# A change to a kernel

A Trainium2 kernel in raw Bass. Each change is traced through the code before it is run; then its result is given, and at the end why.

## The inputs

From the reference program:

~~~python
D_MODEL = 1024
BATCH = 1
SEQ = 512
DEPTH = 2
DEC_BATCH = 8
DEC_SEQ = 16
PAST_LEN = 256
CHUNK = 64
N_A = DEPTH // 2
N_B = DEPTH - N_A
HEAD_A = 64
H_A = D_MODEL // HEAD_A
LORA_DECAY = 64
LORA_AAA = 64
LORA_GATE = 128
HEAD_B = 64
H_B = D_MODEL // HEAD_B
D_B = H_B * HEAD_B
D_FF = -(-8 * D_MODEL // (3 * 256)) * 256
QBLK = 128
RMS_EPS = 1e-5
GN_EPS = 64e-5
SCALE = HEAD_B ** -0.5
F32 = jnp.float32
kernel_name = 'rwkv7_fox_yoco_stream_step'
_drawn_inputs = setup_inputs
def setup_inputs(seed: int = 0) -> dict:
    key = jax.random.key(seed)
    ks = iter(jax.random.split(key, 48))
    nrm = lambda shape, scale: scale * jax.random.normal(next(ks), shape, jnp.float32)
    uni = lambda shape, lo, hi: jax.random.uniform(next(ks), shape, jnp.float32, lo, hi)
    D = D_MODEL
    return {
        'x_prompt': nrm((BATCH, SEQ, D), 1.0),
        'x_sample': nrm((DEC_BATCH, DEC_SEQ, D), 1.0),
        'state_shift': nrm((N_A, DEC_BATCH, D), 1.0),
        'state_wkv': nrm((N_A, DEC_BATCH, H_A, HEAD_A, HEAD_A), 0.5),
        'cache_k': nrm((DEC_BATCH, PAST_LEN, H_B, HEAD_B), 1.0),
        'cache_v': nrm((DEC_BATCH, PAST_LEN, H_B, HEAD_B), 1.0),
        'cache_logf': jax.nn.log_sigmoid(uni((DEC_BATCH, PAST_LEN, H_B), 1.0, 4.0)),
        'ln1_g': 1.0 + nrm((DEPTH, D), 0.02),
        'ln2_g': 1.0 + nrm((DEPTH, D), 0.02),
        'w_gate': nrm((DEPTH, D, D_FF), D ** -0.5),
        'w_up': nrm((DEPTH, D, D_FF), D ** -0.5),
        'w_down': nrm((DEPTH, D_FF, D), D_FF ** -0.5),
        'mu': uni((N_A, 6, D), 0.0, 1.0),
        'w_r': nrm((N_A, D, D), D ** -0.5),
        'w_k': nrm((N_A, D, D), D ** -0.5),
        'w_v': nrm((N_A, D, D), D ** -0.5),
        'w_o': nrm((N_A, D, D), D ** -0.5),
        'w0': uni((N_A, D), -5.0, 1.0),
        'w1': nrm((N_A, D, LORA_DECAY), D ** -0.5),
        'w2': nrm((N_A, LORA_DECAY, D), 0.1 * LORA_DECAY ** -0.5),
        'a0': nrm((N_A, D), 0.5),
        'a1': nrm((N_A, D, LORA_AAA), D ** -0.5),
        'a2': nrm((N_A, LORA_AAA, D), 0.1 * LORA_AAA ** -0.5),
        'g1': nrm((N_A, D, LORA_GATE), D ** -0.5),
        'g2': nrm((N_A, LORA_GATE, D), LORA_GATE ** -0.5),
        'k_k': 0.85 + nrm((N_A, D), 0.02),
        'k_a': 1.0 + nrm((N_A, D), 0.02),
        'r_k': nrm((N_A, H_A, HEAD_A), 0.1),
        'lnx_g': 1.0 + nrm((N_A, D), 0.02),
        'lnx_b': nrm((N_A, D), 0.02),
        'kv_g': 1.0 + nrm((D,), 0.02),
        'w_kvf': nrm((D, 2 * D_B + H_B), D ** -0.5),
        'b_f': uni((H_B,), 1.0, 4.0),
        'w_q': nrm((N_B, D, D_B), D ** -0.5),
        'w_ob': nrm((N_B, D_B, D), D_B ** -0.5),
        'final_g': 1.0 + nrm((D,), 0.02),
    }
def setup_inputs(seed=0):
    import zlib
    import numpy as np
    out = dict(_drawn_inputs(seed))
    spreads = {}
    factors = {'ln2_g': 2.987,
     'w1': 8.0,
     'w2': 8.0,
     'k_k': 8.794,
     'k_a': 2.703,
     'lnx_g': 4.817,
     'lnx_b': 4.442,
     'kv_g': 2.771,
     'final_g': 8.655,
     'cache_k': 3.299,
     'cache_v': 2.954,
     'cache_logf': 8.0}
    for name, (base, spread) in spreads.items():
        noise = np.random.default_rng([zlib.crc32(name.encode()), seed]).standard_normal(out[name].shape)
        drawn = base * np.exp(spread * noise) if base else spread * noise
        out[name] = __import__('jax').numpy.asarray(drawn.astype(out[name].dtype))
    for name, factor in factors.items():
        out[name] = (out[name] * factor).astype(out[name].dtype)
    return out
~~~

## The kernel

This version passes the check below. Parts that the changes do not touch are left out, as marked.

~~~python
import numpy as np
D = 1024
P = 128
NF = D // P
TP = 512
NS = 8
TS = 16
T = TP + NS * TS
HALF = T // 2
NT = T // P
NPT = TP // P
HD = 64
# ... lines 13 to 33 left out
def tables():
# ... lines 35 to 51 left out
    keep = np.ones(T)
# ... lines 53 to 67 left out
def chunk_stream():
# ... lines 69 to 72 left out
    def ffn(layer):
        out, at = [], 0
# ... lines 75 to 84 left out
def build(nc, src, dst):
# ... lines 86 to 88 left out
    MUL, ADD, SUB, MAX = ALU.mult, ALU.add, ALU.subtract, ALU.max
# ... lines 90 to 116 left out
    r_t = fixed("r_t", [NF, T])
# ... lines 118 to 159 left out
    gram = rec("gram", [2, 2, NT, 4, P])
    sig_w = rec("sig_w", [T])
    gate_a = rec("gate_a", [T])
    c_sum = rec("c_sum", [T])
    c_mid = rec("c_mid", [T])
# ... lines 165 to 182 left out
    ra = rec("ra", [2, 2, T])
    assert rec.at <= rings_at
# ... lines 185 to 188 left out
    s_from = ring0("s_from", [2, NS * TS])
    inv_n = ring0("inv_n", [NT, P])
    inv_t = in_ring(2 * slot_size - 4 * 2 * NT * P)("inv_t", [2, NT, 2, P])
    bk_tok = in_ring(4 * slot_size - 4 * 2 * NT * P)("bk_tok", [2, NT, 2, P])
    off = in_ring(4 * slot_size + 4 * 2 * NT * P)("off", [2, NT, HD])
    merge_tab = in_ring(4 * slot_size + 4 * 2 * NT * P + 4 * 2 * NT * HD)("merge_tab", [TABLE_W - MERGE_AT])
    packed = in_ring(4 * slot_size + 4 * 2 * NT * P + 4 * 2 * NT * HD + 4 * (TABLE_W - MERGE_AT))
    inv_f = packed("inv_f", [NT, 2, HD])
    gram_f = packed("gram_f", [2, NT, HD])
# ... lines 198 to 210 left out
    key_decay = fox("key_decay", [2, 2, TP])
    past_decay = fox("past_decay", [2, PAST + P])
    prob2 = fox("prob2", [2, TP])
# ... lines 214 to 222 left out
    prob0 = ring3("prob0", [2, TP])
    prob1 = ring3("prob1", [2, TP])
    ring5 = in_ring(5 * slot_size)
    prob_t = ring5("prob_t", [2, 2, TP])
    prob3 = Space(low_wa_at, rkv_at)("prob3", [2, TP])
    probs = (prob0, prob1, prob2, prob3)
    decay_prompt = nc.dram_tensor("decay_prompt", (NH, TP), F32, kind="Internal").ap()
    decay_rows = nc.dram_tensor("decay_rows", (NH * TS, P), F32, kind="Internal").ap()
    ps = nc.alloc_psum_tensor("ps", [P, 8, 512], F32)
    def tab(name, rows=P):
        lo, hi = TABLE[name]
        if lo >= MERGE_AT:
            return merge_tab[0:rows, lo - MERGE_AT:hi - MERGE_AT]
        return table[0:rows, lo:hi]
# ... lines 237 to 239 left out
    ident = tab("ident")
# ... lines 241 to 245 left out
    def S(name):
        if name not in semaphores:
            semaphores[name] = nc.alloc_semaphore(name)
        return semaphores[name]
# ... lines 250 to 252 left out
    def take(key, bank, width=1):
        waits = sorted({owner[b] for b in range(bank, bank + width) if owner[b] is not None})
        place[key] = (bank, uses[bank], waits)
        uses[bank] += 1
        for b in range(bank, bank + width):
            owner[b] = (bank, uses[bank])
# ... lines 259 to 264 left out
    def filled(eng, key):
        bank, n, _ = place[key]
        eng.wait_ge(bank_filled[bank], n + 1)
        return bank
# ... lines 269 to 283 left out
    C_R, C_L, C_K, C_V, C_O = (first_of[w] for w in ("w_r", "w_lora", "w_k", "w_v", "w_o"))
# ... lines 285 to 287 left out
    def lin_plan(c, n=4):
        flipped = C_KV <= c < C_F
        for q in range(n):
            take(("lin", c, q), (c + flipped) % 2 * 4 + q)
    RING_SLOT, RING_BEFORE, RING_LOADS = {}, {}, {}
    newest, loads = [None, None], [0, 0]
    for c in range(len(stream)):
        if c != C_L:
            at = (c + (C_K <= c < C_O)) % 2
            loads[at] += 1
            RING_SLOT[c], RING_BEFORE[c], RING_LOADS[c] = at, newest[at], loads[at]
            newest[at] = c
    MIXES = (("r", 0), ("w", 1), ("a", 4), ("g", 5), ("k", 2), ("v", 3))
    SAMPLE = NT - 1
    HALF_STATES = NS // 2 * HD
    PARTS = range(2)
    R_OF, A_OF = 0, 1
    def slot(t):
        return (t + 1) % NT
    def part_slots(part, n):
        if part:
            return 3, NT
        return (0 if n < SAMPLE_LEVELS else 1), 3
    def rms_plan(j, c):
        take(("rms", j), 2 if c % 2 and c != C_KV else 6, 2)
    def ffn_plan(l):
        for part, tiles in enumerate(FFT):
# ... lines 315 to 318 left out
            for mc in range(D // CW):
                for q in range(4):
                    take(("down", l, part, mc, q), (mc % 2) * 4 + q)
    take(("rms", 0), 6, 2)
    for c in range(C_R, C_L):
        if c - C_R >= 2:
            take(("low", c - C_R - 2), c % 2 * 4 + 2, 2)
        lin_plan(c)
    take(("low", 2), 2, 2)
    for c in range(C_K, C_V):
        lin_plan(c)
    for c in range(C_V, C_O):
        lin_plan(c, 3)
        if c == C_V:
            take(("zw", 0), 2, 2)
            take(("za", 0), 6, 2)
        if c == C_V + 1:
            take(("ss", 0), 6, 2)
    ROUNDS = range(NF + 2)
    PHASES = [("off", 0), ("add", 0)] + [(ph, n) for n in range(1, len(LEVELS)) for ph in ("inv", "off", "add")]
    SLOTS = len(PHASES)
    STEPS = {k: [] for k in range(SLOTS)}
# ... lines 341 to 357 stand in the diff
        for k in range(SLOTS if i < NF else LAST_SLOTS):
            if tile_of(i):
                phase, n = PHASES[k]
                for part in PARTS:
                    if phase == "add":
                        for hh in range(2):
                            take(("add", i, part, hh, n), 2 * part + hh)
                    else:
                        take((phase, i, part, n), 2 * part + (phase == "off"))
            if tile_of(i + 1) and k == 0:
                take(("zw", i + 1), 4, 2)
                take(("za", i + 1), 6, 2)
            if tile_of(i) and k == 1:
                take(("bk_tok", i, 0), 4)
                take(("bk_tok", i, 1), 5)
# ... lines 373 to 379 stand in the diff
                        take(("y", i - 1, n), 5)
                        take(("state", i - 1, n), 6)
                    elif step in ("pre", "u"):
                        take((step, i - 1, n), 4)
                    elif step == "s_state":
                        for g, bank in enumerate((4, 7)):
                            take(("s_state", i - 1, g), bank)
                    else:
# ... lines 388 to 394 stand in the diff
            if i == NF and k in LAST_OUTPUT_AT:
                take(LAST_OUTPUT_AT[k], 0, 2)
            if i == NF and k in (3, 11):
                for q in range(2):
                    take(("lin", C_O, q if k == 3 else 2 + q), 2 + q if k == 3 else q)
    for q in range(4):
        if q == 2:
            take(("y_t", NF - 1), 6, 2)
        take(("lin", C_O + 1, q), 4 + q)
    for c in range(C_O + 2, C_O + 4):
        for q in range(4):
            take(("lin", c, q), (c + 1) % 2 * 4 + q)
# ... lines 407 to 413 left out
    take(("f",), 6, 2)
# ... lines 415 to 417 left out
    UNITS = []
    for g in range(NF):
        left = {"p": iter(range(NPT - 1, -1, -1)), "s": iter(range(2))}
        UNITS += [(kind, g, next(left[kind])) for kind in KINDS.get(g, "pspspp")]
    NU = len(UNITS)
# ... lines 423 to 432 left out
    def o_t_at(i):
        return i - 6 if 6 <= i < NU + 6 and is_sample(i - 6) else None
# ... lines 435 to 437 left out
    for i in range(NU + 6):
        if i < NU:
            take(("score", i), i % 2 * 2, 1 if is_sample(i) else 2)
        if 3 <= i < NU + 3:
            take(("prob", i - 3), *prob_banks(i - 3))
        if 4 <= i < NU + 4 and out_key(i - 4) not in place:
            take(out_key(i - 4), 7 if is_sample(i - 4) else 6)
        if o_t_at(i) is not None:
            take(("o_t", o_t_at(i)), 3)
# ... lines 447 to 449 left out
    take(("rms", 4), 6, 2)
# ... lines 451 to 456 left out
    class Chain:
        def __init__(self, eng, name):
            self.eng, self.sem, self.n = eng, S(name), 0
        def mark(self, ins):
            ins.then_inc(self.sem, 1)
            self.n += 1
        def wait(self):
            self.eng.wait_ge(self.sem, self.n)
        def __call__(self, ins):
            self.mark(ins)
            self.wait()
# ... lines 468 to 630 left out
        before = [u for u in USERS[:use[user]] if x_of(u)[0] is x_of(user)[0]]
# ... lines 632 to 687 left out
    def dve_square_sum(dve, j, k0, k1, sq, tmp):
        for k in range(max(1, k0), k1):
# ... lines 690 to 692 left out
            dve.tensor_tensor(tmp[:, :], sq[:, 0, :] if k == 1 else tmp[:, :], sq[:, k % 2, :], ADD).then_inc(S("summed"), 1)
# ... lines 694 to 875 left out
    def act_first(act, chain):
# ... lines 877 to 920 left out
        for n in range(D // CW):
# ... lines 922 to 929 left out
            elif n == 2:
                for k in range(SLOTS):
# ... lines 932 to 955 left out
    def pool_first(pool, chain):
# ... lines 957 to 959 left out
        for k in range(SLOTS):
            pool_prepare(pool, 0, k, chain)
    def dve_first(dve, chain):
# ... lines 963 to 965 left out
        dve.tensor_scalar(one_minus_mu[:, :, :], vec[:, mu0:mu0 + 6, :], -1.0, 1.0, MUL, ADD).then_inc(S("one_minus_mu_made"), 1)
# ... lines 967 to 969 left out
        for k in range(NF + 2):
            if k < NF:
                dve.scalar_tensor_tensor(xn[:, k, :, 1:], by_streams(h[:, k, :]), col("ln1_0", k), by_streams(rms_inv0[:, :]), MUL, MUL)
                dve.scalar_tensor_tensor(xn[:, k, 1:NG - NS, 0], h[:, k, TS - 1:TP - 1:TS], col("ln1_0", k),
                                         rms_inv0[:, TS - 1:TP - 1:TS], MUL, MUL).then_inc(S("normed"), 1)
# ... lines 975 to 993 left out
        dve.tensor_scalar(low_g[:, :], low_g[:, :], 0.5, 0.5, MUL, ADD).then_inc(S("low_g_made"), 1)
        dve.wait_ge(S("tables_in"), 16 * 2)
        chain(dve.tensor_scalar(half_w0a0[:, :, :], vec[:, VECTORS.index("w0"):VECTORS.index("w0") + 2, :], 0.5, None, MUL))
        chain(dve.tensor_scalar(one_minus_ka[:, :], vec[:, VECTORS.index("k_a"), :], -1.0, 1.0, MUL, ADD))
        for hh in range(2):
            chain(dve.tensor_scalar(rk_heads[:, :, hh], vec[:, VECTORS.index("r_k"), :], tab("head")[:, hh:hh + 1], None, MUL))
# ... lines 1000 to 1012 left out
        for k in range(7, SLOTS):
            dve_prepare(dve, 0, k, chain)
    def dve_mix(dve, mi, k):
        e = NF * mi + k
        dve.wait_ge(S("kept"), e + 1)
        dve.scalar_tensor_tensor(by_streams(mix_at(e)), xn[:, k, :, 0:TS], col(f"mu{MIXES[mi][1]}", k), by_streams(mix_at(e)),
                                 MUL, ADD).then_inc(S("mixed"), 1)
# ... lines 1020 to 1030 left out
    def act_token_groups(act, c, n):
        for q in range(3):
            bank = filled(act, ("lin", c, q))
            nt = min(2, NT - 2 * q)
# ... lines 1035 to 1066 left out
    def score(f, hh, u, which):
        return gram[:, f % 2, hh, slot(u), ("ab", "br", "kr", "ka").index(which), :]
    def v_of(f, n, hh):
        return v_tok[:, n, f * P + hh * HD:f * P + (hh + 1) * HD]
    def pe_rec(pe, i):
        for k in range(SLOTS):
# ... lines 1073 to 1078 left out
                pe_logits(pe, i + 1)
            if tile_of(i) and k in (1, 2):
                pe_key_tokens(pe, i, k)
            if tile_of(i + 1) and k == 1:
                pe_norms(pe, i + 1)
            if tile_of(i - 1) and not states_first:
# ... lines 1085 to 1091 stand in the diff
    def pe_last_round(pe):
        f = NF - 1
        for k in range(LAST_SLOTS):
            pe_states(pe, f, k)
            if 3 <= k < 9:
                pe_part(pe, C_O, "o", (k - 3,), (0, 1))
            if k in LAST_OUTPUT_AT:
                step, of = LAST_OUTPUT_AT[k]
                pe_output(pe, of, step)
# ... lines 1101 to 1124 left out
    def pe_norms(pe, f):
        pe.wait_ge(S("kk_squared"), f + 1)
        bank = claim(pe, ("ss", f))
        for b in range(2):
            mm = pe.matmul(ps[:, bank + b, 0:HALF], tab("head_ones"), e_neg[:, b * HALF:(b + 1) * HALF], start=True, stop=True)
        fill(mm, ("ss", f))
    def pe_grams(pe, f, u):
# ... lines 1132 to 1134 left out
        pe.wait_ge(S("r_made"), 2 * f + (1 if u < NPT - 1 else 2))
        at = slice(u * P, (u + 1) * P)
        banks = [claim(pe, ("gram", f, 0, u))]
        if f == 0 and u:
            pe_filler(pe, banks[0], 2)
        banks.append(claim(pe, ("gram", f, 1, u)))
        for hh, bank in enumerate(banks):
            rows = slice(hh * HD, (hh + 1) * HD)
            pe.matmul(ps[:, bank, 0:P], ra[rows, f % 2, A_OF, at], bk[rows, 0, at], start=True, stop=True)
        for hh, bank in enumerate(banks):
            rows = slice(hh * HD, (hh + 1) * HD)
            pe.matmul(ps[:, bank, P:2 * P], bk[rows, 0, at], ra[rows, f % 2, R_OF, at], start=True, stop=True)
        for hh, bank in enumerate(banks):
            rows = slice(hh * HD, (hh + 1) * HD)
            mm = pe.matmul(ps[:, bank, 2 * P:4 * P].rearrange("p (a t) -> p a t", a=2), bk[rows, 1, at],
                           ra[rows, f % 2, :, at], start=True, stop=True)
            fill(mm, ("gram", f, hh, u))
    def pe_key_tokens(pe, f, k):
        for j in ((0, 1) if k == 1 else (2,)):
            bank = claim(pe, ("bk_tok", f, j))
            for n in range(2 * j, min(2 * j + 2, NT)):
                for q in range(2):
                    at = (n % 2 * 2 + q) * P
                    mm = pe.transpose(ps[:, bank, at:at + P], bk[:, q, n * P:(n + 1) * P], ident)
            fill(mm, ("bk_tok", f, j))
    def pe_bonus(pe, f):
        pe.wait_ge(S("rk_made"), f + 1)
        bank = claim(pe, ("bonus", f))
        for t in range(NT):
# ... lines 1164 to 1166 left out
    def pe_merge(pe, f, k):
        phase, n = PHASES[k]
        m = LEVELS[n]
        for part in PARTS:
# ... lines 1171 to 1180 left out
            elif phase == "off":
                if n == 0:
                    for u in range(u0, u1):
                        for hh in range(2):
                            emptied(pe, ("gram", f, hh, (u + NT - 1) % NT))
# ... lines 1186 to 1192 left out
                for u in range(u0, u1):
                    for hh in range(2):
                        if n in PACKED:
                            a = gram_f[:, hh, u, :]
                        else:
                            a = gram[:, f % 2, hh, u, 0, 0:P:2] if n == 0 else gram[:, f % 2, hh, u, 0, 0:HD]
# ... lines 1199 to 1202 left out
            else:
# ... lines 1204 to 1211 left out
                for u in range(u0, u1):
                    for hh, bank in enumerate(banks):
                        rows = slice(hh * HD, (hh + 1) * HD)
                        mm = pe.matmul(ps[:, bank, (u - u0) * HD:(u - u0 + 1) * HD], inv_n[rows, u, :] if n else tab("even")[rows],
# ... lines 1216 to 1218 left out
    def pe_states(pe, f, k):
        b = f % 2
        if k == 3:
# ... lines 1222 to 1224 left out
            for j in range(3):
                emptied(pe, ("bk_tok", f, j))
            pe.wait_ge(S("state_zeroed"), f + 1)
            pe.wait_ge(S("state_s_in"), 16 * (f + 1))
        for step, n in STEPS[k]:
            ts = slice(n * P, (n + 1) * P)
            if step == "pre":
# ... lines 1232 to 1234 left out
                pe.matmul(ps[:, bank, 0:P], ra[:, b, A_OF, ts], state_p[:, :, :], start=True, stop=False)
# ... lines 1236 to 1238 left out
            elif step == "u":
# ... lines 1240 to 1244 left out
            elif step == "out":
                in_y, in_state = claim(pe, ("y", f, n)), claim(pe, ("state", f, n))
                pe.matmul(ps[:, in_y, 0:P], ra[:, b, R_OF, ts], state_p[:, :, :], start=True, stop=False)
                for hh in range(2):
                    pe.matmul(ps[:, in_y, hh * HD:(hh + 1) * HD], score(f, hh, n, "kr"), v_of(f, n, hh), start=False, stop=False)
                pe.matmul(ps[:, in_state, 0:P], bk_tok[:, b, n, 1, :], v_tok[:, n, f * P:(f + 1) * P], start=True, stop=False)
                emptied(pe, ("u", f, n))
                mm = pe.matmul(ps[:, in_state, 0:P], bk_tok[:, b, n, 0, :], u_tok[:, :, :], start=False, stop=True)
# ... lines 1253 to 1256 left out
            elif step == "s_from":
                bank = claim(pe, ("s_from", f))
                for s in range(NS):
                    for hh in range(2):
                        rows = slice(hh * HD, (hh + 1) * HD)
                        mm = pe.matmul(ps[rows, bank, s * 2 * TS:(s + 1) * 2 * TS].rearrange("p (q t) -> p q t", q=2), state_s[rows, s, :],
                                       ra[rows, b, :, TP + s * TS:TP + (s + 1) * TS], start=True, stop=True)
                fill(mm, ("s_from", f))
            elif step == "s_pre":
                emptied(pe, ("s_from", f))
                bank = claim(pe, ("s_pre", f))
                pe.matmul(ps[:, bank, 0:P], s_from[:, A_OF, :], ident, start=True, stop=False)
                for hh in range(2):
                    mm = pe.matmul(ps[:, bank, hh * HD:(hh + 1) * HD], score(f, hh, SAMPLE, "ka"), v_of(f, SAMPLE, hh), start=False, stop=hh == 1)
                fill(mm, ("s_pre", f))
            elif step == "s_u":
                emptied(pe, ("s_pre", f))
                bank = claim(pe, ("s_u", f))
# ... lines 1275 to 1277 left out
                fill(mm, ("s_u", f))
            elif step == "s_out":
                emptied(pe, ("s_u", f))
                bank = claim(pe, ("s_out", f))
                pe.matmul(ps[:, bank, 0:P], s_from[:, R_OF, :], ident, start=True, stop=False)
# ... lines 1283 to 1286 left out
                fill(mm, ("s_out", f))
            else:
                banks = [claim(pe, ("s_state", f, g)) for g in range(2)]
                pe.wait_ge(S("spread_made"), f + 1)
                pe.wait_ge(S("v_spread_made"), f + 1)
                for q in range(2):
                    for g, bank in enumerate(banks):
                        rows = slice(g * HD, (g + 1) * HD)
                        for hh in range(2):
                            out = ps[hh * HD:(hh + 1) * HD, bank, 0:HALF_STATES].rearrange("p (s i) -> p s i", s=NS // 2)
                            mm = pe.matmul(out, bk_tok[rows, b, SAMPLE, q, hh * HD:(hh + 1) * HD], spread[rows, q, hh, :, :],
                                           start=q == 0, stop=q == 1)
                        if q:
                            fill(mm, ("s_state", f, g))
    def bonus_v(f):
        return s_v[:, :] if f < NF - 2 else bk[:, 1, :]
    def pe_output(pe, f, step):
        if step == "y_t":
            pe.wait_ge(S("y_normed"), f + 1)
            bank = claim(pe, ("y_t", f))
            for t in range(NT):
                mm = pe.transpose(flat_pair(bank)[:, t * P:(t + 1) * P], k_t[:, f, t * P:(t + 1) * P], ident)
            fill(mm, ("y_t", f))
        elif step == "sv_t":
            pe.wait_ge(S("sv_made"), f + 1)
            bank = claim(pe, ("sv_t", f))
            for t in range(NT):
                mm = pe.transpose(flat_pair(bank)[:, t * P:(t + 1) * P], bonus_v(f)[:, t * P:(t + 1) * P], ident)
            fill(mm, ("sv_t", f))
        else:
            pe.wait_ge(S("low_g2_in"), 16 * (f + 1))
            bank = claim(pe, ("zg", f))
            for b in range(2):
                mm = pe.matmul(ps[:, bank + b, 0:HALF], low_g2[:, f % 3, :], low_g[:, b * HALF:(b + 1) * HALF], start=True, stop=True)
# ... lines 1321 to 1326 stand in the diff
                act_sigmoids(act, i + 1)
            if tile_of(i) and k in (1, 3):
                act_key_tokens(act, i, k)
            if tile_of(i - 2) and k == 2:
# ... lines 1331 to 1338 stand in the diff
                act_prepare(act, i + 1, k, chain)
            if tile_of(i - 2) and k == 16:
                act_scaled(act, i - 2)
            if i == NF - 1 and k == SLOTS - 4:
                filled(act, ("s_state", NF - 2, 1))
# ... lines 1344 to 1349 stand in the diff
        act.wait_ge(S("y_centred"), f + 1)
        act.activation(r_t[:, f, :], k_t[:, f, :], ACT.Square).then_inc(S("y_squared"), 1)
    def act_last_round(act, chain):
        f, done = NF - 1, NF - 2
        act_x_hi(act, "o", NF - 3, r_t[:, NF - 3, :], emptied_at("zg", NF - 3))
        for k in range(1, LAST_SLOTS):
            if k == LAST_SLOTS - 1:
                make_hi(act, C_O + 1)
            if k == 1:
                bank = filled(act, ("zg", f))
                read(act.activation(halves(ra[:, 0, 0, :]), pair_of(bank), ACT.Copy), ("zg", f))
# ... lines 1361 to 1367 left out
            elif k == 11:
                act_x_hi(act, "o", done, r_t[:, done, :], emptied_at("zg", done))
        act_square(act, f)
        act_roots(act, NF, f, chain)
        act_x_hi(act, "o", f, r_t[:, f, :], (S("last_output_made"), 1))
    def act_key_tokens(act, f, k):
        for j in ((0, 1) if k == 1 else (2,)):
            bank = filled(act, ("bk_tok", f, j))
            nt = min(2, NT - 2 * j)
            read(act.activation(bk_tok[:, f % 2, 2 * j:2 * j + nt, :, :],
                                ps[:, bank, 0:2 * nt * P].rearrange("p (t q n) -> p t q n", t=nt, q=2), ACT.Copy), ("bk_tok", f, j))
    def act_bonus(act, f):
        bank = filled(act, ("bonus", f))
        if f >= 3:
            act.wait_ge(S("sv_made"), f - 2)
        read(act.activation(bonus[:, f % 3, :, :], ps[:, bank, 0:2 * NT].rearrange("p (t h) -> p t h", h=2), ACT.Copy), ("bonus", f))
    def act_scaled(act, f):
        act.wait_ge(S("var_made"), f + 1)
        bank = filled(act, ("y_t", f))
        read(act.activation(r_t[:, f, :], flat_pair(bank), ACT.Identity, scale=col("lnx_g", f), bias=col("lnx_b", f)), ("y_t", f))
    def act_sigmoids(act, f):
        if f:
            act.wait_ge(S("sums_made"), f)
            act.wait_ge(S("k_made"), f)
# ... lines 1392 to 1399 stand in the diff
        if tile_of(f):
            emptied(act, ("ss", f))
            chain.mark(act.activation(tmp_q[:, :], tmp_q[:, :], ACT.Ln, scale=float(2 ** 24)))
        chain.wait()
        if done is not None and tile_of(done):
            act.activation(stats[:, 1, :], stats[:, 1, :], ACT.Exp, scale=-0.5).then_inc(S("std_made"), 1)
        if tile_of(f):
            act.activation(tmp_q[:, :], tmp_q[:, :], ACT.Exp, scale=-0.5, bias=tab("log_shift")).then_inc(S("kk_root"), 1)
    def act_seeds(act, f):
        act.activation(inv_t[:, f % 2, :, :, 0:P:2].rearrange("p u h c -> p (u h) c"),
                       ident[:, 0:P:2].unsqueeze(1).broadcast_to([P, 2 * NT, HD]), ACT.Copy).then_inc(S("inv_seeded"), 1)
    def act_blocks(act, f, k):
# ... lines 1412 to 1428 left out
        elif phase == "off" and n + 1 in PACKED:
# ... lines 1430 to 1433 left out
            else:
                for hh in range(2):
                    for u in range(NT):
                        emptied(act, ("gram", f, hh, u))
            act.activation(gram_f[:, :, :, :].rearrange("p h u (b c) -> p (h u) b c", c=m),
                           gram[:, f % 2, :, :, 0, :].rearrange("p h u (b c) -> p (h u) b c", c=2 * m)[:, :, :, 0:m], ACT.Copy) \
               .then_inc(S("gram_packed"), 1)
    def act_states(act, f, k):
        for step, n in STEPS[k]:
            if step == "u":
# ... lines 1444 to 1447 left out
            elif step == "out":
                bank = filled(act, ("y", f, n))
                read(act.activation(k_t[:, f, n * P:(n + 1) * P], ps[:, bank, 0:P], ACT.Copy), ("y", f, n))
            elif step == "s_from":
                bank = filled(act, ("s_from", f))
                if f:
                    filled(act, ("s_out", f - 1))
                read(act.activation(s_from[:, :, :].rearrange("p q (s t) -> p q s t", s=NS),
                                    ps[:, bank, 0:2 * NS * TS].rearrange("p (s q t) -> p q s t", s=NS, q=2), ACT.Copy), ("s_from", f))
            elif step == "s_u":
                bank = filled(act, ("s_u", f))
                if f:
                    act.wait_ge(S("spread_made"), f)
                read(act.activation(su_tok[:, :, :], ps[:, bank, 0:P].rearrange("p (h i) -> p h i", h=2), ACT.Copy), ("s_u", f))
            elif step == "s_out":
# ... lines 1463 to 1469 stand in the diff
            act.activation(c_mid[:, :], c_mid[:, :], ACT.Exp, scale=-GAMMA)
            act.activation(c_sum[:, :], c_sum[:, :], ACT.Exp, scale=-GAMMA)
            act.activation(decays[:, f % 3, :], decays[:, f % 3, :], ACT.Exp, scale=-GAMMA).then_inc(S("decays_made"), 1)
    def pool_rec(pool, i, chain):
        for k in range(SLOTS):
# ... lines 1475 to 1480 left out
            if tile_of(i - 1) and k == 6:
                f = i - 1
                if f:
                    filled(pool, ("s_state", f - 1, 1))
                if f >= 2:
                    filled(pool, ("sv_t", f - 2))
                pool.tensor_tensor(spread[:, 1, :, :, :],
                                   v_tok[:, SAMPLE, f * P:(f + 1) * P].rearrange("p (h i) -> p h i", h=2).unsqueeze(2)
                                   .broadcast_to([P, 2, NS // 2, HD]),
# ... lines 1490 to 1496 stand in the diff
                pool.tensor_tensor(state_s[:, :, :], state_s[:, :, :], decays[:, f % 3, NPT:].unsqueeze(2).broadcast_to([P, NS, HD]), MUL) \
                    .then_inc(S("state_s_made"), 1)
            if tile_of(i) and k == 8:
                pool.wait_ge(S("k_decayed"), i + 1)
                pool.tensor_tensor(k_t[:, i, :], r_t[:, i, :], k_t[:, i, :], MUL).then_inc(S("rk_made"), 1)
    def stream_of_row():
        a = tab("stream")
# ... lines 1504 to 1510 left out
    def pool_prepare(pool, f, k, chain):
        if k == 5:
            pool.wait_ge(S("kk_root"), f + 1)
            pool.tensor_tensor(kk[:, :], kk[:, :], tmp_q[:, :], MUL).then_inc(S("kk_normed"), 1)
        elif k == 7:
            pool.wait_ge(S("kk_normed"), f + 1)
            pool.wait_ge(S("gate_a_made"), f + 1)
            pool.tensor_tensor(tmp_q[:, :], kk[:, :], gate_a[:, :], MUL).then_inc(S("kk_a_made"), 1)
# ... lines 1519 to 1534 stand in the diff
                dve_merge(dve, i, k)
            if tile_of(i + 1) and k == 0:
                dve_keys(dve, i + 1)
            if tile_of(i + 1) and k == 1:
                dve_halve(dve, i + 1, chain)
            if tile_of(i + 1) and k == 2:
                dve_norms(dve, i + 1)
            if tile_of(i - 2):
                if k == 0:
                    dve_sums(dve, i - 2, chain)
                elif k == 1:
# ... lines 1546 to 1563 stand in the diff
            dve_x_lo(dve, "o", k, r_t[:, k, :])
        for k in range(LAST_SLOTS):
            if k == 0:
                make_lo(dve, C_O)
                dve_sums(dve, done, chain)
                small(0)
# ... lines 1570 to 1572 left out
            elif k == 2:
                small(2)
                dve_bonus(dve, done)
# ... lines 1576 to 1583 left out
            elif k in (8, 9):
                dve_output(dve, done, k - 8)
                if k == 9:
                    dve_bonus(dve, f)
            elif k == 11:
                emptied(dve, ("zg", f))
                bank = filled(dve, ("sv_t", f))
                read(dve.scalar_tensor_tensor(ra[:, 0, 1, :], flat_pair(bank), col("lnx_b", f), ra[:, 0, 0, :], ADD, MUL), ("sv_t", f))
# ... lines 1592 to 1600 left out
        read(dve.scalar_tensor_tensor(r_t[:, f, :], flat_pair(bank), col("lnx_g", f), ra[:, 0, 0, :], MUL, MUL), ("y_t", f))
        emptied(dve, ("y_t", f))
        dve.tensor_tensor(r_t[:, f, :], r_t[:, f, :], ra[:, 0, 1, :], ADD).then_inc(S("last_output_made"), 1)
        small(f)
    def dve_variance(dve, f):
        dve.wait_ge(S("y_squared"), f + 1)
        dve.tensor_reduce(stats[:, 1, :], r_t[:, f, :].rearrange("p (g i) -> p g i", i=HD), AX.X, ADD).then_inc(S("var_made"), 1)
    def dve_normed(dve, f):
        groups = k_t[:, f, :].rearrange("p (g i) -> p g i", i=HD)
        dve.wait_ge(S("std_made"), f + 1)
        dve.tensor_tensor(groups, groups, stats[:, 1, :].unsqueeze(2).broadcast_to([P, 2 * NT, HD]), MUL).then_inc(S("y_normed"), 1)
# ... lines 1612 to 1620 left out
    def dve_halve(dve, f, chain):
        emptied(dve, ("zw", f))
        chain.mark(dve.tensor_scalar(sig_w[:, :], sig_w[:, :], 0.5, 0.5, MUL, ADD))
        emptied(dve, ("za", f))
        dve.tensor_scalar(gate_a[:, :], gate_a[:, :], 0.5, 0.5, MUL, ADD).then_inc(S("gate_a_made"), 1)
    def gram_masks(name):
        a = tab(name)
        return bass.AP(a.tensor, a.offset, [list(a.ap[0]), [P, 2], [P, 2], [1, P]])
    def dve_grams(dve, f, u):
        if f >= 2:
            filled(dve, ("y", f - 2, NPT - 1))
        for hh in range(2):
            key = ("gram", f, hh, u)
            bank = filled(dve, key)
            read(dve.tensor_tensor(gram[:, f % 2, hh, slot(u), :, :].rearrange("p (k q) t -> p k q t", k=2),
# ... lines 1636 to 1664 stand in the diff
            dve.scalar_tensor_tensor(ra[:, f % 2, A_OF, :], kk[:, :], -1.0, c_sum[:, :], MUL, MUL).then_inc(S("a_made"), 1)
    def dve_merge(dve, f, k):
        phase, n = PHASES[k]
        m = LEVELS[n]
        for part in PARTS:
            u0, u1 = part_slots(part, n)
            if phase == "off":
# ... lines 1672 to 1675 left out
                lm = tab("level")[:, 64 * n:64 * (n + 1)].unsqueeze(1).broadcast_to([P, u1 - u0, 64])
                read(dve.tensor_tensor(off[:, n % 2, u0:u1, :], ps[:, bank, 0:(u1 - u0) * 64].rearrange("p (u c) -> p u c", c=64),
                                       lm, MUL), key)
            else:
                if n == 1:
                    dve.wait_ge(S("inv_seeded"), f + 1)
                for hh in range(2):
# ... lines 1683 to 1690 left out
                    read(dve.tensor_tensor(z, before, ps[:, bank, 0:(u1 - u0) * 64].rearrange("p (u b c) -> p u b c", u=u1 - u0, c=m),
                                           ADD), key)
    def dve_states(dve, f, k, chain):
        for step, n in STEPS[k]:
            if step == "pre":
# ... lines 1696 to 1703 left out
                chain.mark(dve.tensor_scalar(state_d[:, :, :], state_p[:, :, :], decays[:, f % 3, n:n + 1], None, MUL))
            elif step == "out":
                bank = filled(dve, ("state", f, n))
                chain.wait()
                filled(dve, ("y", f, n))
                for hh in range(2):
                    rows = slice(hh * HD, (hh + 1) * HD)
                    ins = dve.scalar_tensor_tensor(state_p[rows, hh, :], ps[rows, bank, rows], decays[rows, f % 3, n:n + 1],
                                                   state_d[rows, hh, :], MUL, ADD)
                read(ins, ("state", f, n))
            elif step == "s_pre":
                bank = filled(dve, ("s_pre", f))
                read(dve.tensor_copy(su_pre[:, :, :], ps[:, bank, 0:P].rearrange("p (h i) -> p h i", h=2)), ("s_pre", f))
            elif step == "s_state":
                for g in range(2):
                    bank = filled(dve, ("s_state", f, g))
                    half = state_s[:, g * NS // 2:(g + 1) * NS // 2, :]
                    read(dve.tensor_tensor(half, half, ps[:, bank, 0:HALF_STATES].rearrange("p (s i) -> p s i", s=NS // 2), ADD),
                         ("s_state", f, g))
        if k == 8:
            emptied(dve, ("s_u", f))
            if f:
                filled(dve, ("s_state", f - 1, 1))
# ... lines 1727 to 1730 left out
    def dve_sums(dve, f, chain):
        for n in range(NPT):
            emptied(dve, ("y", f, n))
        emptied(dve, ("s_out", f))
        chain.mark(dve.tensor_reduce(stats[:, 0, :], k_t[:, f, :].rearrange("p (g i) -> p g i", i=HD), AX.X, ADD))
    def dve_centre(dve, f, chain):
        groups = k_t[:, f, :].rearrange("p (g i) -> p g i", i=HD)
        chain.wait()
        dve.scalar_tensor_tensor(groups, stats[:, 0, :].unsqueeze(2).broadcast_to([P, 2 * NT, HD]), -1.0 / HD, groups, MUL, ADD) \
           .then_inc(S("y_centred"), 1)
    def dve_bonus(dve, f):
        emptied(dve, ("bonus", f))
        if f < NF - 2:
            filled(dve, ("s_state", f + 1, 1))
        elif f == NF - 2:
            filled(dve, ("bk_tok", NF - 1, 2))
        else:
            filled(dve, ("sv_t", f - 1))
        dve.tensor_tensor(bonus_v(f).rearrange("p (t h i) -> p t h i", t=NT, h=2),
                          v_tok[:, :, f * P:(f + 1) * P].rearrange("p t (h i) -> p t h i", h=2),
                          bonus[:, f % 3, :, :].unsqueeze(3).broadcast_to([P, NT, 2, HD]), MUL).then_inc(S("sv_made"), 1)
    def dve_output(dve, f, step):
        out_f = r_t[:, f, :]
        if step == 0:
            emptied(dve, ("y_t", f))
            bank = filled(dve, ("sv_t", f))
            read(dve.tensor_tensor(out_f, out_f, flat_pair(bank), ADD), ("sv_t", f))
        elif step == 1:
            emptied(dve, ("sv_t", f))
            bank = filled(dve, ("zg", f))
            read(dve.tensor_tensor(halves(out_f), halves(out_f), pair_of(bank), MUL), ("zg", f))
    def pe_fox(pe):
# ... lines 1763 to 1766 left out
            pe_tokens(pe, c, "kv")
        pe_pair(pe, ("f",), C_F, P, "kv")
        for c in range(C_Q, C_Q + 4):
            pe_features(pe, c, "q")
        for i in range(NU + 6):
            if i < NU:
# ... lines 1773 to 1786 stand in the diff
        if kind == "s":
            pe.wait_ge(S(f"past_k{a % 2}_in"), 16 * (a // 2 + 1))
            pe.wait_ge(S("q_stream_made"), a + 1)
            for keys, of in ((slice(0, PAST), past_k[:, a % 2, :, :]), (slice(PAST, PAST + P), key_t[:, :, TP:T])):
                for f4 in range(4):
                    f = 4 * n + f4
                    mm = pe.matmul(ps[32 * f4:32 * f4 + 32, bank, keys], q_stream[:, a, f, :], of[:, f, :], start=True, stop=True)
        else:
            keys = (n + 1) * P
            for hh in range(2):
                rows = slice(hh * HD, (hh + 1) * HD)
                mm = pe.matmul(ps[:, bank + hh, 0:keys], query_t[rows, a, n * P:(n + 1) * P], key_t[rows, a, 0:keys], start=True, stop=True)
        fill(mm, ("score", i))
    def pe_prob_t(pe, i):
# ... lines 1801 to 1804 left out
        for hh in range(1 if is_sample(i) else 2):
            for b in range(keys):
                at = ps[:, bank + hh, b * P:(b + 1) * P] if wide else ps[:, bank, (hh * keys + b) * P:(hh * keys + b + 1) * P]
                mm = pe.transpose(at, probs[i % 4][:, hh, b * P:(b + 1) * P], ident)
        fill(mm, key)
    def pe_out(pe, i):
        kind, a, n = UNITS[i]
        key = out_key(i)
        bank = claim(pe, key) if kind == "s" or n == NPT - 1 else place[key][0]
        emptied(pe, ("prob", i))
        if kind == "s":
            pe.wait_ge(S(f"past_v{a % 2}_in"), 16 * (a // 2 + 1))
            for b in range(3):
                for f4 in range(4):
                    f = 4 * n + f4
                    v = past_v[:, a % 2, b, f * P:(f + 1) * P] if b < 2 else v_tok[:, SAMPLE, f * P:(f + 1) * P]
                    mm = pe.matmul(ps[32 * f4:32 * f4 + 32, bank, 0:P], prob_t[:, i % 2, 0, b * P + 32 * f4:b * P + 32 * f4 + 32], v,
                                   start=b == 0, stop=b == 2)
        else:
            for b in range(n + 1):
                for hh in range(2):
                    out = ps[hh * HD:(hh + 1) * HD, bank, n * P:(n + 1) * P]
                    mm = pe.matmul(out, v_tok[:, b, a * P + hh * HD:a * P + (hh + 1) * HD], prob_t[:, i % 2, hh, b * P:(b + 1) * P],
                                   start=b == 0, stop=b == n)
        if kind == "s" or n == 0:
            fill(mm, key)
        else:
            mm.then_inc(S("pv_done"), 1)
    def out_done(i):
# ... lines 1834 to 1836 left out
        return S("pv_done"), (NPT - 1) * a + NPT - n
    def act_fox(act, chain):
# ... lines 1839 to 1859 left out
        for i in range(NU + 6):
            if 3 <= i < NU + 3:
# ... lines 1862 to 1870 left out
            if i < NU:
# ... lines 1872 to 1880 left out
            if 0 <= j < NU:
# ... lines 1882 to 1887 left out
                elif n == 0:
                    key = out_key(j)
                    bank = filled(act, key)
                    read(act.activation(query_t[:, a, 0:TP], ps[:, bank, :], ACT.Copy), key)
            j = o_t_at(i)
            if j is not None:
# ... lines 1894 to 1896 left out
                for pp in range(2):
                    rows = slice(pp * HD, (pp + 1) * HD)
                    v = ps[rows, bank, 0:P].rearrange("p (f c) -> p f c", f=4)[:, :, pp * TS:(pp + 1) * TS]
                    ins = act.activation(query_t[rows, 4 * half:4 * half + 4, TP + s * TS:TP + (s + 1) * TS], v, ACT.Copy)
# ... lines 1901 to 1904 left out
    def dve_fox(dve, chain):
# ... lines 1906 to 1921 left out
        read(dve.tensor_scalar(halves(logf[:, :]), pair_of(bank, 2 * NH), b_f[0:2 * NH, :], None, ADD), ("f",))
# ... lines 1923 to 1928 left out
        dve.tensor_scalar(log_u[:, :], log_e[:, :], 1.0, None, ADD).then_inc(S("f_u_made"), 1)
        dve.wait_ge(S("f_ln_made"), 1)
        chain(dve.tensor_scalar(log_u[:, :], log_u[:, :], -1.0, None, ADD))
        chain(dve.tensor_scalar(log_m[:, :], log_u[:, :], 0.0, None, ALU.is_equal))
        chain(dve.tensor_tensor(log_u[:, :], log_u[:, :], log_m[:, :], ADD))
# ... lines 1934 to 1938 left out
        chain(dve.tensor_tensor(log_l[:, :], log_l[:, :], log_m[:, :], ADD))
# ... lines 1940 to 1942 left out
        def one(n):
            return tab("ones", 2 * NH)[:, 0:1].broadcast_to([2 * NH, n])
        dve.tensor_tensor_scan(c_new[:, 0:TP], one(TP), logf[:, 0:TP], 0.0, MUL, ADD)
        dve.tensor_tensor_scan(c_new[:, TP:T], tab("keep", 2 * NH)[:, TP:T], logf[:, TP:T], 0.0, MUL, ADD).then_inc(S("decay_made"), 1)
# ... lines 1947 to 1983 left out
    def pool_fox(pool, chain):
# ... lines 1985 to 1994 left out
        for i in range(NU):
            kind, a, n = UNITS[i]
            if kind == "s":
# ... lines 1998 to 2006 left out
                ins = pool.tensor_tensor(past_decay[:, n, PAST:], new_rows[:, n, :], s_mask[:, a, :], ADD)
            else:
# ... lines 2009 to 2013 left out
                ins = pool.tensor_tensor(last, last, tab("causal").unsqueeze(1).broadcast_to([P, 2, P]), ADD)
# ... lines 2015 to 2019 left out
        for hh in range(2):
# ... lines 2021 to 2023 left out
    with block:
        @block.sync
        def _(sp):
# ... lines 2027 to 2096 left out
            sp.dma_start(decay_prompt, c_new[0:NH, 0:TP]).then_inc(S("decay_prompt_stored"), 16)
# ... lines 2098 to 2289 left out
~~~

## The check

Each version is built for the chip and then run in the instruction-level simulator with its race detector on. The run must end, and the outputs must be finite and agree with the reference within bounds. A version can fail by a data race, a semaphore race, a deadlock, NaN or inf, wrong values, a read of memory that it has not written, or a refusal by the build. The simulator fills memory that was never written with NaN and refuses most reads of bytes that still belong to an earlier tile.

## Change 1, to the kernel above

~~~diff
--- before.py
+++ after.py
@@ -341,17 +341,17 @@
     for n in range(NPT):
         for j, step in enumerate(("pre", "u", "out")):
             STEPS[3 * (n + 1) + j].append((step, n))
-    for k, step, hh in ((4, "s_from", 0), (6, "s_pre", 0), (7, "s_u", 0), (9, "s_out", 0), (14, "s_state", 0)):
+    for k, step, hh in ((4, "s_from", 0), (6, "s_pre", 0), (7, "s_u", 0), (9, "s_out", 0), (11, "s_state", 0)):
         STEPS[k].append((step, hh))
     def tile_of(f):
         return 0 <= f < NF
-    FIRST_GRAM = SLOTS - NT
+    FIRST_GRAM = SLOTS - NT - 1
     LAST_SLOTS = 15
     OUTPUT_AT = {15: "y_t", 17: "sv_t", 18: "zg"}
     LAST_OUTPUT_AT = {1: ("zg", NF - 1), 7: ("y_t", NF - 2), 8: ("sv_t", NF - 2), 9: ("zg", NF - 2), 10: ("sv_t", NF - 1)}
     def gram_plan(f, u):
         for hh in range(2):
-            take(("gram", f, hh, u), 4 + hh)
+            take(("gram", f, hh, u), (4, 5 if u or f == 0 else 7)[hh])
     for u in range(NT):
         gram_plan(0, u)
     for i in range(NF + 1):
@@ -373,7 +373,7 @@
             if tile_of(i + 1) and k == 1:
                 take(("ss", i + 1), 6, 2)
             if tile_of(i) and k == 2:
-                take(("bk_tok", i, 2), 4)
+                take(("bk_tok", i, 2), 5)
             if tile_of(i - 1):
                 for step, n in STEPS[k]:
                     if step == "out":
@@ -388,7 +388,7 @@
                         take((step, i - 1), 5 if step == "s_out" else 7)
             if tile_of(i) and k == 10:
                 take(("bonus", i), 7)
-            if tile_of(i + 1) and k >= FIRST_GRAM:
+            if tile_of(i + 1) and FIRST_GRAM <= k < FIRST_GRAM + NT:
                 gram_plan(i + 1, k - FIRST_GRAM)
             if i < NF and tile_of(i - 2) and k in OUTPUT_AT:
                 take((OUTPUT_AT[k], i - 2), 6, 2)
@@ -1085,7 +1085,7 @@
                 pe_states(pe, i - 1, k)
             if tile_of(i) and k == 10:
                 pe_bonus(pe, i)
-            if tile_of(i + 1) and k >= FIRST_GRAM:
+            if tile_of(i + 1) and FIRST_GRAM <= k < FIRST_GRAM + NT:
                 pe_grams(pe, i + 1, k - FIRST_GRAM)
             if tile_of(i - 2) and k in OUTPUT_AT:
                 pe_output(pe, i - 2, OUTPUT_AT[k])
@@ -1321,6 +1321,8 @@
             fill(mm, ("zg", f))
     def act_rec(act, i, chain):
         for k in range(SLOTS):
+            if tile_of(i) and k == 11:
+                act_bonus(act, i)
             if tile_of(i):
                 act_blocks(act, i, k)
             if tile_of(i + 1) and k == 0:
@@ -1331,8 +1333,6 @@
                 act_square(act, i - 2)
             if k == 4:
                 act_roots(act, i + 1, i - 2, chain)
-            if tile_of(i) and k == 11:
-                act_bonus(act, i)
             if tile_of(i - 1):
                 act_states(act, i - 1, k)
             if tile_of(i + 1):
@@ -1344,6 +1344,8 @@
                 make_hi(act, C_O)
             if i == NF - 1 and k >= SLOTS - 5:
                 act_x_hi(act, "o", k - (SLOTS - 5), r_t[:, k - (SLOTS - 5), :], emptied_at("zg", k - (SLOTS - 5)))
+            if tile_of(i + 2) and k == SLOTS - 1:
+                act.preload_act_table_set("exp_and_others")
             if tile_of(i + 1) and k == SLOTS - 1:
                 act_seeds(act, i + 1)
     def act_square(act, f):
@@ -1392,8 +1394,9 @@
         for key, dst_t, n in ((("zw", f), sig_w, 0), (("za", f), gate_a, 1)):
             bank = filled(act, key)
             read(act.activation(halves(dst_t[:, :]), pair_of(bank), ACT.Tanh, scale=0.5, bias=half_w0a0[:, n, f:f + 1]), key)
-        act.preload_act_table_set("natural_log_exp_and_others")
     def act_roots(act, f, done, chain):
+        if tile_of(f):
+            act.preload_act_table_set("natural_log_exp_and_others")
         if done is not None and tile_of(done):
             act.wait_ge(S("var_made"), done + 1)
             chain.mark(act.activation(stats[:, 1, :], stats[:, 1, :], ACT.Ln, scale=1.0 / HD, bias=tab("eps_gn")))
@@ -1463,7 +1466,7 @@
                 bank = filled(act, ("s_out", f))
                 read(act.activation(k_t[:, f, TP:T], ps[:, bank, 0:P], ACT.Copy), ("s_out", f))
     def act_prepare(act, f, k, chain):
-        if k == 12:
+        if k == 8:
             act.wait_ge(S("sums_made"), f + 1)
             filled(act, ("ss", f))
             act.activation(e_neg[:, :], c_mid[:, :], ACT.Exp, scale=GAMMA)
@@ -1490,7 +1493,7 @@
                                    stream_of_row(), MUL).then_inc(S("v_spread_made"), 1)
             if tile_of(i + 1):
                 pool_prepare(pool, i + 1, k, chain)
-            if tile_of(i - 1) and k == 15:
+            if tile_of(i - 1) and k == 13:
                 f = i - 1
                 for g in range(2):
                     emptied(pool, ("s_state", f, g))
@@ -1519,16 +1522,17 @@
             pool.wait_ge(S("kk_a_made"), f + 1)
             chain(pool.tensor_scalar(gate_a[:, :], gate_a[:, :], col("k_a", f), one_minus_ka[:, f:f + 1], MUL, ADD))
             pool.tensor_tensor(k_t[:, f, :], k_t[:, f, :], gate_a[:, :], MUL).then_inc(S("k_made"), 1)
-        elif k == 13:
+        elif k == 9:
             pool.wait_ge(S("k_made"), f + 1)
             pool.wait_ge(S("decays_made"), f + 1)
             if f:
                 filled(pool, ("bk_tok", f - 1, 2))
             pool.tensor_tensor(bk[:, 1, :], k_t[:, f, :], e_neg[:, :], MUL).then_inc(S("k_decayed"), 1)
-            for n, at in ((NPT - 2, slice(0, TP - P)), (NPT - 1, slice(TP - P, T))):
-                if f >= 2:
-                    filled(pool, ("y", f - 2, n))
-                pool.tensor_tensor(ra[:, f % 2, R_OF, at], r_t[:, f, at], c_mid[:, at], MUL).then_inc(S("r_made"), 1)
+        elif k in (12, 15):
+            n, at = (NPT - 2, slice(0, TP - P)) if k == 12 else (NPT - 1, slice(TP - P, T))
+            if f >= 2:
+                filled(pool, ("y", f - 2, n))
+            pool.tensor_tensor(ra[:, f % 2, R_OF, at], r_t[:, f, at], c_mid[:, at], MUL).then_inc(S("r_made"), 1)
     def dve_rec(dve, i, chain):
         for k in range(SLOTS):
             if tile_of(i) and PHASES[k][0] != "inv":
@@ -1546,18 +1550,18 @@
                     dve_centre(dve, i - 2, chain)
                 elif k == 3:
                     dve_variance(dve, i - 2)
-                elif k == 5:
+                elif k == 8:
                     dve_normed(dve, i - 2)
-                elif k == 15:
-                    dve_bonus(dve, i - 2)
             if tile_of(i - 1):
                 dve_states(dve, i - 1, k, chain)
+            if tile_of(i - 2) and k == 12:
+                dve_bonus(dve, i - 2)
             if tile_of(i + 1):
                 dve_prepare(dve, i + 1, k, chain)
-            if tile_of(i + 1) and k >= FIRST_GRAM:
+            if tile_of(i + 1) and FIRST_GRAM <= k < FIRST_GRAM + NT:
                 dve_grams(dve, i + 1, k - FIRST_GRAM)
-            if tile_of(i - 2) and k >= 17:
-                dve_output(dve, i - 2, k - 17)
+            if tile_of(i - 2) and k in (17, 19):
+                dve_output(dve, i - 2, (k - 17) // 2)
     def dve_last_round(dve, chain):
         f, done = NF - 1, NF - 2
         def small(k):
@@ -1636,29 +1640,31 @@
                                    ps[:, bank, :].rearrange("p (k q t) -> p k q t", k=2, q=2),
                                    gram_masks("mask_p" if u < NPT else "mask_s"), MUL), key)
     def dve_prepare(dve, f, k, chain):
-        if k == 10:
+        if k == 5:
             chain.wait()
             if f:
                 dve.wait_ge(S("r_made"), 2 * f)
-            chain(dve.tensor_tensor_scan(c_sum[:, :], tab("keep"), sig_w[:, :], 0.0, MUL, ADD))
+            chain.mark(dve.tensor_tensor_scan(c_sum[:, :], tab("keep"), sig_w[:, :], 0.0, MUL, ADD))
+        elif k == 6:
+            chain.wait()
             mid = c_sum[:, HD - 1:TP:P]
             dve.tensor_tensor(c_mid[:, 0:TP].rearrange("p (n t) -> p n t", n=NPT), c_sum[:, 0:TP].rearrange("p (n t) -> p n t", n=NPT),
                               mid.unsqueeze(2).broadcast_to([P, NPT, P]), SUB)
             chain.mark(dve.tensor_copy(c_mid[:, TP:T], c_sum[:, TP:T]))
-        elif k == 11:
+        elif k == 7:
             d = decays[:, f % 3, :]
             chain.wait()
             dve.tensor_tensor(d[:, 0:NPT - 1], c_mid[:, P - 1:TP - P:P], c_sum[:, P + HD - 1:TP:P], ADD)
             dve.tensor_copy(d[:, NPT - 1:NPT], c_mid[:, TP - 1:TP])
             chain(dve.tensor_copy(d[:, NPT:], c_mid[:, TP + TS - 1:T:TS]))
             dve.tensor_tensor(c_sum[:, :], c_mid[:, :], sig_w[:, :], SUB).then_inc(S("sums_made"), 1)
-        elif k == 13:
+        elif k == 10:
             dve.wait_ge(S("kk_a_made"), f + 1)
             dve.wait_ge(S("decays_made"), f + 1)
             if f:
                 filled(dve, ("bk_tok", f - 1, 2))
             dve.tensor_tensor(bk[:, 0, :], tmp_q[:, :], e_neg[:, :], MUL).then_inc(S("b_made"), 1)
-        elif k == 14:
+        elif k == 13:
             dve.wait_ge(S("kk_normed"), f + 1)
             if f >= 2:
                 filled(dve, ("pre", f - 2, NPT - 1))
@@ -1773,14 +1779,14 @@
                 pe_scores(pe, i)
             if 3 <= i < NU + 3:
                 pe_prob_t(pe, i - 3)
+            if 4 <= i < NU + 4:
+                pe_out(pe, i - 4)
             j = o_t_at(i)
             if j is not None:
                 key = ("o_t", j)
                 emptied(pe, out_key(j))
                 bank = claim(pe, key)
                 fill(pe.transpose(ps[:, bank, 0:P], o_tok[:, UNITS[j][2], :], ident), key)
-            if 4 <= i < NU + 4:
-                pe_out(pe, i - 4)
     def pe_scores(pe, i):
         kind, a, n = UNITS[i]
         bank = claim(pe, ("score", i))
~~~

### Trace

1. Hunks in order.
 - Plan: `s_state` moves from slot 14 to 11. `FIRST_GRAM` drops by one. `gram` (f>0, u=0, hh=1) moves from bank 5 to bank 7. `bk_tok` 2 moves from bank 4 to bank 5. The gram window is bounded to NT slots, in the plan and in `pe_rec`.
 - ACT: `act_bonus` goes first in slot 11. The `exp_and_others` preload comes at slot end, and the log set is preloaded in `act_roots`. `act_prepare` moves from 12 to 8.
 - Pool: the `state_s` multiply moves from 15 to 13. `bk[:,1]` moves from 13 to 9. The `ra` R halves move to 12 and 15.
 - DVE: `dve_normed` 5→8, `dve_bonus` 15→12, outputs to 17 and 19. `dve_prepare` goes from 10, 11, 13, 14 to 5, 6, 7, 10, 13.
 - Fox: PE issues `pe_out` before the `o_t` transpose.

2. Sizes. T=640, NT=5, NPT=4, NF=8. `LEVELS` is not printed. The old `dve_output(..., k - 17)` and the step table ending at 14 fit SLOTS=20, which seven levels give (2+3*6). Then `FIRST_GRAM`=14 and grams sit at 14..18. Slot 11 is an "inv" phase, 17 "inv", 18 "off", 19 "add".

3. Does bank order in the plan match PE issue order?
 - Bank 4: u(2) at 10, `s_state` g0 at 11, pre(3) at 12, u(3) at 13, gram at 14.
 - Bank 7: s_u at 7, bonus at 10, `s_state` g1 at 11, gram(u=0) at 14, y_t at 15.
 - Bank 5: bk_tok 1 at k=1, bk_tok 2 at k=2, y(0) at 5, s_out at 9, y(3) at 14, gram(u=1) at 15.
 PE calls states, bonus, grams, outputs in that order within a slot, as the plan does. For i=0 there is no `s_state`, so gram follows bonus on bank 7. `gram_plan(0,u)` keeps 4 and 5. Order agrees.

4. Can slot 11 deadlock over bonus? PE's `s_state` claim on bank 7 needs ACT to have read bonus(i). If states are issued before the merge in that slot, ACT's `act_blocks` at k=11 would wait on a merge PE has not issued. `act_bonus` now stands before `act_blocks`, and it needs only `filled(act, ("bonus", f))`, issued at PE k=10. Its `sv_made` wait is for f-2, reached in round f-1. No cycle.

5. Are the inputs of `s_state` ready at 11? PE waits `spread_made` and `v_spread_made` at f+1. Pool makes the latter at k=6. The printed part of DVE's k==8 block waits on `emptied(dve, ("s_u", f))`, which ACT clears at k=7; the body that follows is left out but unmoved. DVE reads both banks at k=11, after "out", and Pool's `emptied` at 13 follows. In the last round `s_state` uses banks 4 and 7, while `sv_t`(7) at 10 and lin at 11 use 0 and 1. No clash.

6. Bank 6/7 tail. y_t at PE 15 waits for gram(u=0), read by DVE at 14, and for state(3), read at 14. sv_t at 17 waits for ACT 16. zg at 18 waits for DVE 17, which needs gram u=3 and sv_t, both issued by PE at 17. DVE 19 empties zg before the next za claim. Closed.

7. R halves. Pool k=12 waits y(i-1,2), filled at PE 11. Pool k=15 waits y(i-1,3), filled at PE 14. The gram for u=0..2 at slots 14..16 needs `r_made` 2f+1. u=3 at 17 needs 2f+2. Each producer is earlier. DVE's A write at 13 waits pre(i-1,3), PE 12.

8. Does DVE's earlier `decays` write collide with Pool's read? In round i it writes slot (i+1)%3 = (i-2)%3, which Pool reads for `state_s` in round i-1 at slot 13. DVE k=5 waits `r_made` ≥ 2(i+1), whose last increment is Pool k=15 of round i-1, after that multiply. The GPSIMD page of the Trainium skill says an instruction completes only when all eight cores are done, and each core takes its share in order. That also covers `c_mid`, which Pool's R product read. `c_sum`'s earlier reader is on DVE itself, and the `chain.wait()` at k=5 covers it.

9. Chain splits. k=5 marks the scan, k=6 begins `chain.wait()`, and k=7 waits again after the `c_mid` mark. The `state_d` marks only add to the count, which `wait` takes whole. The scan needs `sig_w`, marked in `dve_halve` and covered by the wait at k=5. These waits matter, since the Trainium skill's Vector page says DRAIN makes no same-engine read after write safe.

10. `e_neg` and `bk`. ACT k=8 waits `sums_made` (DVE 7) and `filled(act, ("ss", f))`, so PE is done with the squares. Pool k=9 and DVE k=10 wait `decays_made`, incremented after the `e_neg` write, and bk_tok(i,2), filled at PE 2. `kk_a_made` comes at Pool 7.

11. Bonus product and spread. At 12 DVE waits s_state(i-1,1), PE 11, which PE issues after the sv_t of the previous round, so both old readers have finished. The next spread write by Pool waits sv_t(f-2). For `dve_normed` at 8, `std_made` comes from ACT 4, and y_t at 15 waits `y_normed`.

12. Activation tables. Round i≤5 ends with the exp set, which the ScalarE page lists with tanh. `act_roots` at k=4 loads the ln+exp set before Ln whenever i+1 is a tile. Round 6 ends without the exp preload, so rounds 7 and 8 still have ln and exp for their roots. Closed for rounds.

13. First tile. Do all the new `dve_prepare` steps run for f=0? `pool_first` loops over all slots and so reaches 9, 12 and 15. `dve_first` prints `for k in range(7, SLOTS): dve_prepare(dve, 0, k, chain)`. The old steps began at 10. The new scan and `c_mid` steps are 5 and 6, which that loop misses. Slot 7 would then read `c_mid` unwritten. Lines 1000 to 1012 just above are left out, and a lower bound of 7 is natural if a first part for k<7 stands there. Whether it does cannot be read, so this stays an open risk, not a shown fault.

14. Fox order. In one trip `o_t_at(i)` is unit i-6 and `pe_out` serves i-4. The transpose waits `emptied(pe, out_key(j))`. The plan already takes `out_key(i-4)` before `o_t`. If i-4 reuses bank 7 while j's rows still occupy it, its claim waits on the evacuation of j, which needs only `pe_out(j)` two trips earlier and not the transpose. Bank 3 is separate from 6 and 7. No cycle appears in the printed lines.

15. Weighing. Banks, semaphores and slots close everywhere they are printed. The riskiest new access is DVE's early write of `decays` and `c_mid`, closed by `dve.wait_ge(S("r_made"), 2 * f)`. The one doubt is step 13: if no earlier call runs steps 5 and 6 for tile 0, an unwritten read of `c_mid` is the first failure. The forecast is a pass with that reservation.

Verdict before the run: it passes the check (chance of passing: 62 in 100).

### Result

The version passed the check. It also gave the right result on a Trainium2 chip.

## Why change 1 passed

A near version deadlocked:

~~~text
DeadlockException: Deadlock detected!
simulate(): machine quiescent with 13 timeline(s) still parked — deadlock:
  Core 0: PE waits for ACT, ACT waits for PE.
  Core 0: PE is stuck at I-6418 (EventSemaphore, just before kernel.py:1297): bank7_read (Sem115) is 9 and must be >= 10. ACT I-1598 (Activation, kernel.py:1385) would add 1, but comes 2 instructions after I-1594, where ACT is stuck; 95 more instructions would add to it.
  Core 0: ACT is stuck at I-1594 (Activation, kernel.py:1431): bank0_filled (Sem100) is 26 and must be >= 27. PE I-6430 (Matmult, kernel.py:1179) would add 1, but comes 11 instructions after I-6418, where PE is stuck; 152 more instructions would add to it.
  Cor
~~~

From that version to this one:

~~~diff
--- before.py
+++ after.py
@@ -1322,4 +1322,6 @@
     def act_rec(act, i, chain):
         for k in range(SLOTS):
+            if tile_of(i) and k == 11:
+                act_bonus(act, i)
             if tile_of(i):
                 act_blocks(act, i, k)
@@ -1332,6 +1334,4 @@
             if k == 4:
                 act_roots(act, i + 1, i - 2, chain)
-            if tile_of(i) and k == 11:
-                act_bonus(act, i)
             if tile_of(i - 1):
                 act_states(act, i - 1, k)
~~~

The tightest new spot is slot 11. The plan takes ("bonus", i) on bank 7 at slot 10 and now ("s_state", i - 1, 1) on bank 7 at slot 11, so PE's `claim(pe, ("s_state", f, g))` waits until ACT has read bonus.

ACT reads it in `act_bonus`. Slot 11 is an "inv" phase, and `act_blocks` waits there for PE's merge on bank 0. The version passes because `if tile_of(i) and k == 11: act_bonus(act, i)` stands before `act_blocks`. Its fill wait is met by PE at slot 10, and its `sv_made` wait by the round before.

The near version called `act_bonus` after `act_blocks`. Its message shows the cycle: PE is stuck at I-6418 on bank7_read, 9 of 10, and ACT I-1598 would add the missing one. ACT is stuck two instructions earlier, at I-1594, on bank0_filled, 26 of 27. PE I-6430, the matmul that would raise it, comes 11 instructions after I-6418. The message thus shows the claim standing ahead of that matmul on PE.

The deciding rule comes from the code and the message: each engine meets its waits in program order. With `s_state` at slot 14, bonus had been read at slot 11, and neither order closed a cycle.

The trace in hindsight. The forecast was right. Step 4 decided it: it named the bank 7 claim, the `act_blocks` wait and the moved `act_bonus`. Its "If states are issued before the merge" rested on left-out lines; the message confirms it for slot 11.

Step 8 is incomplete where it says "`c_sum`'s earlier reader is on DVE itself": ACT also reads it, in `act.activation(c_sum[:, :], c_sum[:, :], ACT.Exp, scale=-GAMMA)`, ordered by `decays_made`, on which DVE waits at slot 10.

Step 13 left open whether slots 5 and 6 run for tile 0; the pass settles that no unwritten read was met there, while the lines remain unprinted. Step 2 inferred seven levels, and 2+3*6=20 agrees with slot 18 in `OUTPUT_AT`.

To carry over. When a step that claims a shared PSUM bank moves to an earlier slot, find the reader that must free the bank and check that no wait ahead of it on its own engine needs work the claiming engine issues after the claim.
